# A change to a kernel

A Trainium2 kernel in raw Bass. Each change is traced through the code before it is run; then its result is given, and at the end why.

## The inputs

From the reference program:

~~~python
D_MODEL = 1024
BATCH = 1
SEQ = 512
DEPTH = 2
DEC_BATCH = 8
DEC_SEQ = 1
PAST_LEN = 512
PAGE_SIZE = 128
DEPTH_A = DEPTH // 2
DEPTH_B = DEPTH - DEPTH_A
A_HEAD = 64
A_HEADS = D_MODEL // A_HEAD
LORA_DECAY = 64
LORA_AAA = 64
LORA_MV = 32
LORA_GATE = 160
LNX_EPS = 64e-5
WINDOWS = (128, 512, 2048)
DILATIONS = (1, 4, 16)
N_GROUPS_B = len(WINDOWS)
B_HEAD = 64
B_HEADS_PER_GROUP = D_MODEL // B_HEAD
B_KV_HEADS = 4
B_REP = B_HEADS_PER_GROUP // B_KV_HEADS
QBLOCK = 128
N_BUCKETS = 32
MAX_DISTANCE = 2048
MOE_GROUPS = 4
MOE_EXPERTS_PER_GROUP = 4
MOE_EXPERTS = MOE_GROUPS * MOE_EXPERTS_PER_GROUP
MOE_TOP_K = 2
MOE_HIDDEN = 512
ALPHA = (2.0 * DEPTH) ** 0.25
BETA = (8.0 * DEPTH) ** -0.25
LN_EPS = 1e-5
kernel_name = 'yoco_rwkv7_dilated_hmoe_step'
~~~

The reference program's inputs, by name, type and shape:

~~~text
x_prompt: float32 [1, 512, 1024]
x_sample: float32 [8, 1, 1024]
state_a_wkv: float32 [1, 8, 16, 64, 64]
state_a_shift: float32 [1, 8, 1024]
cache_kv_g0: float32 [8, 128, 2, 4, 64]
cache_kv_g1: float32 [8, 512, 2, 4, 64]
cache_kv_g2: float32 [8, 512, 2, 4, 64]
ln_g: float32 [2, 2, 1024]
ln_b: float32 [2, 2, 1024]
a_mu: float32 [1, 6, 1024]
a_w_rkv: float32 [1, 3, 1024, 1024]
a_w0: float32 [1, 1024]
a_w1: float32 [1, 1024, 64]
a_w2: float32 [1, 64, 1024]
a_a0: float32 [1, 1024]
a_a1: float32 [1, 1024, 64]
a_a2: float32 [1, 64, 1024]
a_v0: float32 [0, 1024]
a_v1: float32 [0, 1024, 32]
a_v2: float32 [0, 32, 1024]
a_g1: float32 [1, 1024, 160]
a_g2: float32 [1, 160, 1024]
a_k_k: float32 [1, 1024]
a_k_a: float32 [1, 1024]
a_r_k: float32 [1, 16, 64]
a_lnx_g: float32 [1, 1024]
a_lnx_b: float32 [1, 1024]
a_w_o: float32 [1, 1024, 1024]
b_w_kv: float32 [1024, 3, 2, 4, 64]
b_w_q: float32 [1, 1024, 3072]
b_w_o: float32 [1, 1024, 1024]
rel_bias: float32 [32, 48]
moe_w_gc: float32 [2, 1024, 4]
moe_b_gc: float32 [2, 4]
moe_w_gf: float32 [2, 1024, 4, 4]
moe_b_gf: float32 [2, 4, 4]
moe_w_gate: float32 [2, 16, 1024, 512]
moe_w_up: float32 [2, 16, 1024, 512]
moe_w_down: float32 [2, 16, 512, 1024]
~~~

## The kernel

This version passes the check below. Parts that the changes do not touch are left out, as marked.

~~~python
import math
from contextlib import ExitStack
import numpy as np
import concourse.bass as bass
from concourse import mybir
F32 = mybir.dt.float32
I32 = mybir.dt.int32
U32 = mybir.dt.uint32
ACT = mybir.ActivationFunctionType
ALU = mybir.AluOpType
AX = mybir.AxisListType.X
D = 1024
SEQ = 512
REQ = 8
ROWS = SEQ + REQ
TILES = 5
KT = D // 128
HALF = ROWS // 2
HEADS = 16
HD = 64
PAIRS = HEADS // 2
CHUNK = 64
CHUNKS = SEQ // CHUNK
# ... lines 24 to 45 left out
    def add(self, name, a):
        full = np.zeros((128, a.shape[1]), np.float32)
        full[:a.shape[0]] = a
        self.at[name] = (self.n, a.shape[1])
        self.parts.append(full)
        self.n += a.shape[1]
# ... lines 52 to 59 left out
def attention_constants():
    c = Layout()
    i = np.arange(128)
    o0 = [(255 - x, 0 <= 255 - x <= 128) for x in range(384)]
    o1 = [(127 - x, 127 - x >= 0) for x in range(160)]
    o2 = [(127 - x, 127 - x >= 0 and (127 - x) % 4 == 0) for x in range(160)]
    c.add("steps", np.concatenate([bias_rows(o0, 1), bias_rows(o1, 4), bias_rows(o2, 4)], 1))
    d0 = [(128 - x, True) for x in range(128)]
    d2 = [(32 - x, True) for x in range(32)]
    own = [(0, True)] * 3
    c.add("decsteps", np.concatenate([bias_rows(d0, 1), bias_rows(d0, 4), bias_rows(d2, 16), bias_rows(own, 1)], 1))
    rq = (i % 32) // 4
    c.add("ownmask", np.tile(np.where(rq[:, None] == np.arange(8)[None], 0.0, NEG).astype(np.float32), (1, 3)))
    return c
def constants():
    c = Layout()
    i = np.arange(128)
    same = (i[:, None] // 64 == i[None, :] // 64).astype(np.float32)
    c.add("ident", np.eye(128, dtype=np.float32))
    c.add("headsum", same)
    c.add("center", np.eye(128, dtype=np.float32) - same / 64)
# ... lines 81 to 87 stand in the diff
    odd = np.block([[strict, incl], [np.zeros((64, 64), np.float32), incl]])
    c.add("gmask", np.concatenate([even, odd], 1))
    c.add("first", np.repeat((np.arange(SEQ) % CHUNK != 0).astype(np.float32)[None], 128, 0))
    c.add("ones", np.ones((128, 128), np.float32))
    c.add("earlier", (i[:, None] < i[None, :]).astype(np.float32))
    c.add("rank16", np.repeat(np.arange(16, 0, -1, dtype=np.float32)[None], 128, 0))
    c.add("valid", np.stack([(np.arange(128) < tile_rows(t)) for t in range(TILES)], 1).astype(np.float32))
    c.add("tileno", np.repeat(np.repeat(np.arange(WORK, dtype=np.float32), EXPERTS)[None], 128, 0))
    c.add("pairno", np.repeat(2.0 * np.arange(WORK // 2, dtype=np.float32)[None], 128, 0))
    c.add("rowno", (i[:, None] + 128 * np.arange(TILES)[None]).astype(np.float32))
    return c
class Core:
    def __init__(self, nc, stack, io):
        self.nc, self.io, self.stack = nc, io, stack
        self.names = 0
        self.layout = constants()
        self.banks = [stack.enter_context(nc.psum_tensor(f"bank{i}", [128, 512], F32)) for i in range(8)]
        self.const = self.sb(stack, "const", [128, self.layout.n])
# ... lines 106 to 128 left out
    def c(self, name, rows=128):
        at, n = self.layout.at[name]
        return self.const[0:rows, at:at + n]
    def att(self, table, name, rows=128):
# ... lines 133 to 153 left out
class Feed:
    def __init__(self, core, chunks):
        self.core, self.chunks, self.first = core, chunks, core.issued
    def upto(self, sp, used_here):
        want = min(self.core.used_at_block + used_here + RING - self.first, len(self.chunks))
        while self.core.issued - self.first < want:
            view, src = self.chunks[self.core.issued - self.first]
            self.core.load_chunk(sp, view, src)
def to_feature_major(core, rows, feats, feed=None, wait=None):
    nc, ps = core.nc, core.banks
    turned, copied = core.sem("turned"), core.sem("turn_copied")
    core.used_at_block = core.used
    with nc.Block() as block:
        @block.sync
        def _(sp):
            if feed:
                feed.upto(sp, 0)
        @block.tensor
        def _(pe):
            for b in range(2 * TILES):
                tile, half = divmod(b, 2)
# ... lines 175 to 183 left out
        def _(dve):
            for b in range(2 * TILES):
                tile, half = divmod(b, 2)
                n = tile_rows(tile)
                dve.wait_ge(turned, b + 1)
                src = ps[b % 8][:, :].rearrange("p (q t) -> p q t", q=4)[:, :, 0:n]
                dve.tensor_copy(feats[:, 4 * half:4 * half + 4, tile * 128:tile * 128 + n], src).then_inc(copied, 1)
def load_inputs(core, xrows, vecs, scope):
# ... lines 192 to 195 left out
    with nc.Block() as block:
        @block.sync
        def _(sp):
            sp.dma_start(core.const[:], io["const"]).then_inc(got, 16)
            for t in range(4):
                sp.dma_start(xrows[:, t, :], io["x_prompt"][0, t * 128:(t + 1) * 128, :]).then_inc(got, 16)
            sp.dma_start(xrows[0:REQ, 4, :], io["x_sample"].rearrange("b s d -> (b s) d")).then_inc(got, 16)
        @block.scalar
        def _(act):
            act.dma_start(vrows[0:48, :], io["a_mu"][0].rearrange("c (k p) -> (c k) p", p=128)).then_inc(got, 16)
            at = 48
            for name in ("a_w0", "a_a0", "a_k_k", "a_k_a", "a_r_k", "a_lnx_g", "a_lnx_b"):
                src = io[name][0]
                src = src.rearrange("(k a) b -> k (a b)", a=2) if name == "a_r_k" else src.rearrange("(k p) -> k p", p=128)
                act.dma_start(vrows[at:at + 8, :], src).then_inc(got, 16)
                at += 8
        @block.tensor
        def _(pe):
            pe.wait_ge(got, 16 * 14)
            pe.transpose(core.banks[0][:, 0:104], vrows[:, :], core.c("ident", 104)[:, 0:104]).then_inc(turned, 1)
        @block.vector
        def _(dve):
            dve.wait_ge(turned, 1)
            dve.tensor_copy(vecs[:, :], core.banks[0][:, 0:104]).then_inc(copied, 1)
def time_mix_projections(core, x, vecs, out, feed):
    nc, ps, io = core.nc, core.banks, core.io
    with ExitStack() as own:
# ... lines 223 to 234 left out
        core.used_at_block = core.used
        order = [(1, "w"), (4, "a"), (0, "r"), (2, "k"), (3, "v")]
        with nc.Block() as block:
            @block.sync
            def _(sp):
                sp.dma_start(w1, io["a_w1"][0].rearrange("(k p) n -> p k n", p=128)).then_inc(small, 16)
                sp.dma_start(w2, io["a_w2"][0]).then_inc(small, 16)
                sp.dma_start(a1, io["a_a1"][0].rearrange("(k p) n -> p k n", p=128)).then_inc(small, 16)
                sp.dma_start(a2, io["a_a2"][0]).then_inc(small, 16)
                sp.dma_start(shrows, io["state_a_shift"][0].rearrange("r (a b) -> r a b", a=2)).then_inc(shift_landed, 16)
                feed.upto(sp, 12)
# ... lines 246 to 261 left out
            def _(pe):
# ... lines 263 to 270 left out
                for n, (c, name) in enumerate(order):
                    pe.wait_ge(mixed, n + 1)
                    m = mix[n % 2]
                    if name in "wa":
                        first, second, lw = (w1, w2, low) if name == "w" else (a1, a2, low)
# ... lines 276 to 328 left out
def time_mix_keys(core, f, vecs, kk, tmp):
    nc, ps = core.nc, core.banks
    step, sq, sm, rt = core.sem("keys_step"), core.sem("square_ready"), core.sem("sum_ready"), core.sem("root_ready")
    core.used_at_block = core.used
    with nc.Block() as block:
        @block.vector
        def _(dve):
            done = 0
# ... lines 337 to 348 left out
            dve.wait_ge(step, done)
            for kt in range(KT):
                chain(dve.tensor_scalar(tmp[:, kt], f["a"][:, kt], -1.0, vecs[:, 72 + kt:73 + kt], ALU.add, ALU.mult))
            dve.wait_ge(step, done)
# ... lines 353 to 356 left out
        def _(act):
            for kt in range(KT):
                act.wait_ge(step, kt + 1)
                act.activation(tmp[:, kt], kk[:, kt], ACT.Square).then_inc(sq, 1)
# ... lines 361 to 367 left out
        def _(pe):
            for kt in range(KT):
                pe.wait_ge(sq, kt + 1)
                if kt >= 4:
                    pe.wait_ge(step, KT + 2 * (kt - 4) + 2)
                for h in range(2):
                    ins = pe.matmul(ps[2 * (kt % 4) + h][:, 0:HALF], core.c("headsum"), tmp[:, kt, h * HALF:(h + 1) * HALF],
                                    start=True, stop=True)
                ins.then_inc(sm, 1)
def decay_sums(core, w):
    with core.nc.Block() as block:
        @block.vector
        def _(dve):
            for p in range(PAIRS):
                dve.tensor_tensor_scan(w[:, p, 0:SEQ], core.c("first"), w[:, p, 0:SEQ], 0.0, ALU.mult, ALU.add)
def time_mix_chunks(core, f, kk):
    nc, ps = core.nc, core.banks
    with ExitStack() as own:
        ars = [core.sb(own, f"ar{i}", [128, PAIRS, 2, 64]) for i in range(2)]
        assert core.issued - core.used <= RING - 2
        spare = [core.ring[:, (core.issued + i) % RING] for i in range(2)]
        bks = [spare[0][:, 1024 * i:1024 * i + 1024].rearrange("p (q b s) -> p q b s", q=PAIRS, b=2) for i in range(2)]
        exs = [spare[1][:, 1024 * i:1024 * i + 1024].rearrange("p (e q s) -> p e q s", e=2, q=PAIRS) for i in range(2)]
        G = core.sb(own, "G", [128, HEADS, 128])
        NB = core.sb(own, "NB", [128, PAIRS, 128])
# ... lines 393 to 398 stand in the diff
        W = core.sb(own, "W", [128, PAIRS, 64])
        M = core.sb(own, "M", [128, PAIRS, 64])
        S = {n: core.sem(n) for n in (
            "zeroed", "exp_done", "staged", "v_staged", "scores", "score_used", "turned_v", "v_used", "solve_x", "x_masked",
            "solve_d", "tt_new", "t_turned", "t_new", "w_ready", "w_copied", "u_ready", "u_copied", "y_ready",
            "y_copied", "m_ready", "m_new", "m_sum", "bk_copied", "passed")}
# ... lines 405 to 410 stand in the diff
            def _(act):
                def exps(c, b):
                    cols = bass.ds(c * CHUNK, CHUNK)
                    act.activation(exs[b][:, 0], f["w"][:, :, cols], ACT.Exp).then_inc(S["exp_done"], 1)
                    act.activation(exs[b][:, 1], f["w"][:, :, cols], ACT.Exp, scale=-1.0).then_inc(S["exp_done"], 1)
                def chunk(c, half, last=False):
                    cols = bass.ds(c * CHUNK, CHUNK)
                    if not last:
                        act.wait_ge(S["m_new"], c + 1)
                        act.sem_inc(S["passed"], 1)
                        exps(c + 1, 1 - half)
                    act.wait_ge(S["scores"], 3 * c + 3)
                    for b in range(2):
                        ins = act.activation(BK[:, 4 * b:4 * b + 4], ps[B_banks[b]][:, :].rearrange("p (q e) -> p q e", q=4), ACT.Copy)
                    ins.then_inc(S["bk_copied"], 1)
# ... lines 426 to 435 stand in the diff
                act.sem_inc(S["y_copied"], 1)
                exps(0, 0)
                with act.Fori(0, CHUNKS // 2 - 1) as i:
                    chunk(2 * i, 0)
                    chunk(2 * i + 1, 1)
                chunk(CHUNKS - 2, 0)
                chunk(CHUNKS - 1, 1, last=True)
            @block.vector
            def _(dve):
                dve.memset(M[:, :, :], 0.0).then_inc(S["zeroed"], 1)
                dve.memset(Z[:, :, :], 0.0).then_inc(S["zeroed"], 1)
                dve.memset(NB[:, :, :], 0.0).then_inc(S["zeroed"], 1)
# ... lines 448 to 470 stand in the diff
                    Gr = G[:, :, :].rearrange("p (q e) s -> p q e s", e=2)
                    gm = core.c("gmask").rearrange("p (e s) -> p e s", e=2)
                    for b in range(4):
                        hp, q = b % 2, b // 2
                        dve.tensor_tensor(Gr[:, 4 * q:4 * q + 4, hp], ps[b][:, :].rearrange("p (q s) -> p q s", q=4),
                                          gm[:, hp:hp + 1, :].to_broadcast([128, 4, 128]), ALU.mult).then_inc(S["score_used"], 1)
                    dve.wait_ge(S["scores"], 3 * c + 2)
                    for hp in range(2):
                        rows = slice(64 * hp, 64 * hp + 64)
                        dve.tensor_copy(NB[rows, :, 64 * hp:64 * hp + 64],
                                        ps[4 + hp][rows, :].rearrange("p (q s) -> p q s", q=8)).then_inc(S["score_used"], 1)
                    dve.wait_ge(S["score_used"], 8 * c + 6)
                    dve.tensor_tensor(X[:, :, :], NB[:, :, :], core.c("level0").rearrange("p (o s) -> p o s", o=1).to_broadcast([128, 8, 128]),
                                      ALU.mult).then_inc(S["score_used"], 1)
                    dve.wait_ge(S["score_used"], 8 * c + 7)
                    dve.tensor_tensor(T[:, :, :], X[:, :, :], core.c("ident").rearrange("p (o s) -> p o s", o=1).to_broadcast([128, 8, 128]),
                                      ALU.add).then_inc(S["score_used"], 1)
                    dve.wait_ge(S["turned_v"], c + 1)
                    for b in range(2):
                        src = ps[b][:, :].rearrange("p (q e i) -> p q e i", q=4, e=2)
# ... lines 491 to 513 stand in the diff
                    for b in range(2):
                        dve.wait_ge(S["u_ready"], 2 * c + b + 1)
                        for hp in range(2):
                            rows = slice(64 * hp, 64 * hp + 64)
                            dve.tensor_copy(Zr[rows, 4 * b:4 * b + 4, hp],
                                            ps[(1, 5)[b]][rows, 0:256].rearrange("p (q i) -> p q i", q=4)).then_inc(S["u_copied"], 1)
                    dve.wait_ge(S["m_ready"], c + 1)
                    dve.tensor_tensor(M[:, :, :], ps[3][:, :].rearrange("p (q i) -> p q i", q=8), M[:, :, :], ALU.add).then_inc(S["m_sum"], 1)
# ... lines 522 to 535 stand in the diff
                    ar, bk = ars[half], bks[half]
                    pe.wait_ge(S["staged"], 7 * c + 7)
                    pe.wait_ge(S["y_copied"], c + 1)
                    pe.wait_ge(S["m_sum"], c + 1)
                    for b in G_banks:
                        hp, q = b % 2, b // 2
                        rows = slice(64 * hp, 64 * hp + 64)
                        for j in range(4):
                            p = 4 * q + j
                            ins = pe.matmul(ps[b][:, j * 128:(j + 1) * 128], bk[rows, p, :, :], ar[rows, p, :, :], start=True, stop=True)
                    ins.then_inc(S["scores"], 1)
                    for hp in range(2):
                        rows = slice(64 * hp, 64 * hp + 64)
                        for p in range(PAIRS):
                            ins = pe.matmul(ps[4 + hp][rows, p * 64:(p + 1) * 64], ar[rows, p, 0, :], bk[rows, p, hp, :],
                                            start=True, stop=True)
                    ins.then_inc(S["scores"], 1)
                    for p in range(PAIRS):
                        ins = pe.transpose(ps[6 + p // 4][:, (p % 4) * 128:(p % 4) * 128 + 128], bk[:, p, :, :], core.c("ident"))
                    ins.then_inc(S["scores"], 1)
                    pe.wait_ge(S["v_staged"], 2 * c + 2)
                    pe.wait_ge(S["score_used"], 8 * c + 8)
                    for p in range(PAIRS):
                        ins = pe.transpose(ps[p // 4][:, (p % 4) * 128:(p % 4) * 128 + 128], vv[:, p, :, :], core.c("ident"))
                    ins.then_inc(S["turned_v"], 1)
                    for b in range(2):
                        for j in range(4):
                            ins = pe.transpose(ps[2 + b][:, j * 128:(j + 1) * 128], T[:, 4 * b + j], core.c("ident"))
                        ins.then_inc(S["t_turned"], 1)
                    pe.wait_ge(S["v_used"], c + 1)
                    pe.wait_ge(S["bk_copied"], c + 1)
                    for level in range(1, 6):
                        for b in range(2):
                            if level == 1:
                                pe.wait_ge(S["t_new"], 10 * c + b + 1)
# ... lines 571 to 588 stand in the diff
                    pe.sem_inc(S["passed"], 1)
                    for p in range(PAIRS):
                        for hp, rows in enumerate(HALVES):
                            o = ps[(0, 4)[p // 4]][rows, p % 4 * 64:p % 4 * 64 + 64]
                            pe.matmul(o, ar[rows, p, 0, :], M[rows, p], start=True, stop=False)
                            ins = pe.matmul(o, G[:, 2 * p + hp, 0:64], Z[:, 2 * p + hp, :], start=False, stop=True)
                        if p % 4 == 3:
                            ins.then_inc(S["w_ready"], 1)
                    for p in range(PAIRS):
                        for hp in range(2):
                            rows = slice(64 * hp, 64 * hp + 64)
                            pe.matmul(ps[2][rows, p * 64:(p + 1) * 64], M[rows, p], ar[rows, p, 1, :], start=p == 0, stop=False)
                    pe.wait_ge(S["tt_new"], 10 * c + 10)
                    for p in range(PAIRS):
                        if p % 4 == 0:
                            pe.wait_ge(S["w_copied"], 2 * c + p // 4 + 1)
                        ins = pe.matmul(ps[(1, 5)[p // 4]][:, p % 4 * 64:p % 4 * 64 + 64], Tt[:, p], W[:, p], start=True, stop=True)
                        if p % 4 == 3:
                            ins.then_inc(S["u_ready"], 1)
                    for p in range(PAIRS):
                        if p % 4 == 0:
                            pe.wait_ge(S["u_copied"], 4 * c + p // 2 + 2)
                            pe.sem_inc(S["passed"], 1)
# ... lines 612 to 620 left out
                    ins.then_inc(S["m_ready"], 1)
                pe.wait_ge(S["zeroed"], 3)
# ... lines 623 to 625 left out
        done = core.sem("state_turned")
        copied, stored = core.sem("state_copied"), core.sem("state_stored")
        Sout = X[0:64, :, :]
        with nc.Block() as block:
            @block.tensor
            def _(pe):
                for p in range(PAIRS):
                    ins = pe.transpose(ps[p // 4][0:64, (p % 4) * 128:(p % 4) * 128 + 128], M[:, p], core.c("ident"))
                ins.then_inc(done, 1)
            @block.vector
            def _(dve):
                dve.wait_ge(done, 1)
                for b in range(2):
                    ins = dve.tensor_copy(Sout[:, 4 * b:4 * b + 4], ps[b][0:64, :].rearrange("p (q s) -> p q s", q=4))
                    ins.then_inc(copied, 1)
            @block.sync
            def _(sp):
                sp.wait_ge(copied, 2)
                out = core.io["wkv_prompt"][0, 0].rearrange("h i j -> i h j")
                sp.dma_start(out, Sout.rearrange("i q (e j) -> i (q e) j", e=2)).then_inc(stored, 16)
                sp.wait_ge(stored, 16)
def time_mix_requests(core, f, kk):
    nc, ps, io = core.nc, core.banks, core.io
# ... lines 649 to 652 left out
    core.used_at_block = core.used
    with ExitStack() as own:
        rows = core.sb(own, "step_rows", [REQ, 6, D])
        with nc.Block() as block:
            @block.tensor
            def _(pe):
                for n, (_, src) in enumerate(names):
                    if n >= 4:
                        pe.wait_ge(copied, 2 * (n - 3))
                    for kt in range(KT):
                        b = 2 * (n % 4) + kt // 4
                        ins = pe.transpose(ps[b][0:REQ, (kt % 4) * 128:(kt % 4 + 1) * 128], src[:, kt, SEQ:ROWS], core.c("ident"))
                    ins.then_inc(turned, 1)
            @block.scalar
            def _(act):
                for n, (name, _) in enumerate(names):
                    act.wait_ge(turned, n + 1)
                    for h in range(2):
                        act.activation(rows[:, n, h * 512:(h + 1) * 512], ps[2 * (n % 4) + h][0:REQ, :],
                                       ACT.Exp if name == "w" else ACT.Copy).then_inc(copied, 1)
            @block.sync
            def _(sp):
                for n in range(6):
                    sp.wait_ge(copied, 2 * n + 2)
                    sp.dma_start(vec_dram[n], rows[:, n, :]).then_inc(stored, 16)
                sp.wait_ge(stored, 96)
# ... lines 679 to 721 left out
            def _(pe):
                pe.wait_ge(back, 16)
                for kt in range(KT):
                    ins = pe.transpose(ps[0][:, kt * 8:kt * 8 + 8], yrows[0:REQ, kt * 128:(kt + 1) * 128], core.c("ident")[0:REQ, 0:REQ])
                ins.then_inc(turned2, 1)
def time_mix_gate(core, x, vecs, f, kk):
    nc, ps, io = core.nc, core.banks, core.io
    y, yc, var, r, k, v = f["w"], f["a"], kk, f["r"], f["k"], f["v"]
    core.used_at_block = core.used
# ... lines 731 to 795 left out
    with nc.Block() as block:
        @block.sync
        def _(sp):
            sp.dma_start(shrows, io["state_a_shift"][0]).then_inc(small, 16)
            sp.dma_start(g1, io["a_g1"][0].rearrange("(k p) n -> p k n", p=128)).then_inc(small, 16)
            sp.dma_start(g2a, io["a_g2"][0, 0:128]).then_inc(small, 16)
            sp.dma_start(g2b, io["a_g2"][0, 128:160]).then_inc(small, 16)
        @block.vector
        def _(dve):
# ... lines 805 to 813 left out
            for mt in range(KT):
                dve.wait_ge(mm, mt + 1)
                for h in range(2):
                    cols = slice(h * HALF, (h + 1) * HALF)
# ... lines 818 to 820 left out
        def _(act):
            act.wait_ge(lw, 1)
            for h in range(2):
                cols = slice(h * HALF, (h + 1) * HALF)
                act.activation(low_a[:, cols], ps[h][:, 0:HALF], ACT.Sigmoid).then_inc(lw, 1)
                act.activation(low_b[:, cols], ps[2 + h][0:32, 0:HALF], ACT.Sigmoid).then_inc(lw, 1)
        @block.tensor
        def _(pe):
# ... lines 829 to 840 left out
            for mt in range(KT):
                if mt >= 4:
                    pe.wait_ge(ev, mt - 3)
                for h in range(2):
                    o, cols = ps[2 * (mt % 4) + h][:, 0:HALF], slice(h * HALF, (h + 1) * HALF)
# ... lines 846 to 849 left out
    nc, ps = core.nc, core.banks
    mm, ev = core.sem("out_product"), core.sem("out_added")
    core.used_at_block = core.used
    with nc.Block() as block:
        @block.sync
        def _(sp):
            feed.upto(sp, 4)
# ... lines 857 to 871 left out
        def _(dve):
            for job in range(4 * TILES):
                q, t = divmod(job, TILES)
                n = tile_rows(t)
                dve.wait_ge(mm, job + 1)
                r = rows[0:n, t, q * 256:(q + 1) * 256]
                dve.scalar_tensor_tensor(r, r, ALPHA, ps[job % 8][0:n, 0:256], ALU.mult, ALU.add).then_inc(ev, 1)
def norm_rows(core, rows, layer, which, stores):
    nc, io = core.nc, core.io
    with ExitStack() as own:
# ... lines 882 to 888 left out
        with nc.Block() as block:
            @block.scalar
            def _(act):
                act.dma_start(gain[:, :], io["ln_g"][layer, which:which + 1, :].to_broadcast([128, D])).then_inc(got, 16)
                act.dma_start(shift[:, :], io["ln_b"][layer, which:which + 1, :].to_broadcast([128, D])).then_inc(got, 16)
                for t in range(TILES):
                    n = tile_rows(t)
                    act.wait_ge(ag, 2 * t + 2)
                    act.activation(mv[0:n, t, 2:3], mv[0:n, t, 3:4], ACT.Ln).then_inc(root, 1)
                    act.wait_ge(root, 2 * t + 1)
                    act.activation(mv[0:n, t, 2:3], mv[0:n, t, 2:3], ACT.Exp, scale=-0.5).then_inc(root, 1)
# ... lines 900 to 919 left out
            def _(pool):
                pool.wait_ge(got, 32)
                for t in range(TILES):
                    n = tile_rows(t)
                    pool.wait_ge(scaled, t + 1)
                    pool.tensor_tensor(rows[0:n, t, :], rows[0:n, t, :], shift[0:n, :], ALU.add).then_inc(final, 1)
            @block.sync
            def _(sp):
                count = 0
                for t in range(TILES):
                    sp.wait_ge(final, t + 1)
                    for dst in stores(t):
                        sp.dma_start(dst, rows[0:tile_rows(t), t, :]).then_inc(out, 16)
                        count += 16
                if count:
                    sp.wait_ge(out, count)
# ... lines 936 to 940 left out
        def _(sp):
            for t in range(4):
                sp.dma_start(rows[:, t, :], io["x_prompt"][0, t * 128:(t + 1) * 128, :]).then_inc(got, 16)
            sp.dma_start(rows[0:REQ, 4, :], io["x_sample"].rearrange("b s d -> (b s) d")).then_inc(got, 16)
            sp.wait_ge(got, 80)
            sp.dma_start(io["shift_prompt"][0], rows[127:128, 3, :]).then_inc(got, 16)
            sp.dma_start(io["shift_sample"][0], rows[0:REQ, 4, :]).then_inc(got, 16)
            sp.wait_ge(got, 112)
# ... lines 949 to 956 left out
def route(core, x, layer, plan):
    nc, ps, io = core.nc, core.banks, core.io
    slot_map = core.dram("slot_map", [(WORK) * 128, 1])
    with ExitStack() as own:
# ... lines 961 to 977 left out
        ex, rk = core.sem("route_exp"), core.sem("ranks")
        zr, zst, scat, mp, mt = core.sem("zeroed"), core.sem("map_zeroed"), core.sem("map_scattered"), core.sem("map_landed"), core.sem("map_turned")
        count = {"n": 0}
        steps = {}
        with nc.Block() as block:
            @block.sync
            def _(sp):
                sp.dma_start(wr[:, :, 0:4], io["moe_w_gc"][layer].rearrange("(k p) g -> p k g", p=128)).then_inc(got, 16)
                sp.dma_start(wr[:, :, 4:20], io["moe_w_gf"][layer].rearrange("(k p) g e -> p k (g e)", p=128)).then_inc(got, 16)
                sp.dma_start(br[:, 0:4], io["moe_b_gc"][layer:layer + 1].to_broadcast([128, 4])).then_inc(got, 16)
                sp.dma_start(br[:, 4:20], io["moe_b_gf"][layer:layer + 1].rearrange("o g e -> o (g e)").to_broadcast([128, 16])).then_inc(got, 16)
# ... lines 989 to 993 left out
            def _(dve):
# ... lines 995 to 1034 left out
                dve.wait_ge(ex, 2)
# ... lines 1036 to 1068 left out
            def _(act):
                act.wait_ge(d, steps["group_logits"])
                act.activation(g[:, :, 2], g[:, :, 1], ACT.Exp).then_inc(ex, 1)
                act.wait_ge(d, steps["pair_logit"])
                act.activation(s[:, :, 7:8], s[:, :, 5:6], ACT.Exp).then_inc(ex, 1)
            @block.tensor
            def _(pe):
# ... lines 1076 to 1091 left out
                pe.transpose(ps[7][:, 0:WORK], mapped[:, :], core.c("ident")[0:WORK, 0:WORK]).then_inc(mt, 1)
# ... lines 1093 to 1102 left out
def expert_tiles(core, layer, plan, results, feed=None):
    nc, ps, io = core.nc, core.banks, core.io
    with ExitStack() as own:
# ... lines 1106 to 1115 left out
        g1, passed = core.sem("gated"), core.sem("passed")
        yd, yc, ys = core.sem("down"), core.sem("down_copied"), [core.sem(f"down_stored{i}") for i in range(2)]
        landed, slot_free = [core.sem(f"expert_weights_landed{j}") for j in range(RING)], core.sem("expert_slot_free")
        core.used_at_block = core.used
# ... lines 1120 to 1125 left out
        with nc.Block() as block:
# ... lines 1127 to 1140 left out
            def _(pool):
                def gather(i, b):
                    pool.tensor_copy(idx[b][:, :], plan["source"][:, bass.ds(2 * i + b, 1)]).then_inc(ix, 1)
                    pool.wait_ge(ix, 2 * i + b + 1)
                    pool.sem_inc(passed, 1)
                    pool.indirect_dma_start(out=xg[b][:, :], out_offset=None, in_=core.table,
                                            in_offset=bass.IndirectOffsetOnAxis(ap=idx[b][:, 0:1], axis=0)).then_inc(gat[b], 16)
# ... lines 1148 to 1158 left out
            def _(pe):
# ... lines 1160 to 1196 left out
                pe.sem_inc(slot_free, RING)
# ... lines 1198 to 1204 left out
            def _(act):
                act.sem_inc(yc, 2)
                for b in range(2):
                    act.sem_inc(ys[b], 16)
                pairs = in_use(act)
                with act.Fori(0, STEPS) as i:
                    with act.If(i < pairs):
                        for b in range(2):
# ... lines 1213 to 1215 left out
                            for m in range(2):
# ... lines 1217 to 1219 left out
                                act.activation(yo[b][:, m * 512:(m + 1) * 512], ps[5 + m][:, :], ACT.Copy).then_inc(yc, 1)
                            act.wait_ge(yc, 2 * w + 4)
                            act.dma_start(results[bass.ds(128 * w, 128), :], yo[b][:, :]).then_inc(ys[b], 16)
                    with act.Else():
                        for b in range(2):
                            act.dma_start(results[bass.ds(128 * (2 * i + b), 128), :], yo[b][:, :]).then_inc(ys[b], 16)
# ... lines 1226 to 1228 left out
            def _(dve):
                def take(b, w, halves=(0, 1)):
                    for half in halves:
                        dve.wait_ge(xt, 2 * w + half + 1)
                        dve.tensor_copy(xT[b][:, 4 * half:4 * half + 4], ps[half][:, :].rearrange("p (q t) -> p q t", q=4)).then_inc(xc, 1)
# ... lines 1234 to 1250 left out
def combine_rows(core, rows, plan, results, feed=None):
    nc = core.nc
    with ExitStack() as own:
        a = [core.sb(own, f"pair{i}", [128, 2, D]) for i in range(2)]
        gat, d, used = [core.sem(f"pair_gathered{i}") for i in range(2)], core.sem("combine"), core.sem("pair_used")
        core.used_at_block = core.used
        with nc.Block() as block:
            @block.sync
            def _(sp):
                if feed:
                    feed.upto(sp, 0)
            @block.gpsimd
            def _(pool):
                for t in range(TILES):
                    n = tile_rows(t)
                    if t >= 2:
                        pool.wait_ge(used, t - 1)
                    for k in range(2):
                        pool.indirect_dma_start(out=a[t % 2][0:n, k, :], out_offset=None, in_=results,
                                                in_offset=bass.IndirectOffsetOnAxis(ap=plan["slots"][0:n, k, t:t + 1], axis=0)).then_inc(gat[t % 2], 16)
# ... lines 1271 to 1284 left out
def moe(core, rows, x, layer, stores, next_chunks=None):
# ... lines 1286 to 1297 left out
def shared_kv(core, x, feed, kF, v0, vcl, vnew, bias):
    nc, ps, io = core.nc, core.banks, core.io
    outs = (io["kv_g0_prompt"], io["kv_g1_prompt"], io["kv_g2_prompt"])
    souts = (io["kv_g0_sample"], io["kv_g1_sample"], io["kv_g2_sample"])
    core.used_at_block = core.used
    with ExitStack() as own:
# ... lines 1304 to 1306 left out
        with nc.Block() as block:
            @block.gpsimd
            def _(pool):
                bias.store(pool)
            @block.sync
            def _(sp):
                feed.upto(sp, 6)
                sp.wait_ge(st, 16 * 12)
                for g in range(2):
                    for c in range(4):
                        src = outs[1 + g][0].rearrange("(i c) s n d -> c i s (n d)", c=4)[c, :, 1, :]
                        sp.dma_start(vcl[:, g, c, :], src).then_inc(vl, 16)
                sp.wait_ge(vl, 128)
# ... lines 1320 to 1345 left out
            def _(act):
# ... lines 1347 to 1352 left out
                for g in range(3):
                    for t in range(TILES):
                        if g == 0 and t < 3:
                            continue
                        src = kv[0:tile_rows(t), t, g * 512:(g + 1) * 512]
                        if t == 4:
                            dst = souts[g].rearrange("r o s n d -> r (o s n d)")
                        else:
                            at = 0 if g == 0 else t * 128
                            dst = outs[g][0].rearrange("t s n d -> t (s n d)")[at:at + 128, :]
# ... lines 1363 to 1377 left out
def query_projection(core, x, feed, qF):
    nc, ps = core.nc, core.banks
    mm, ev = core.sem("q_product"), core.sem("q_copied")
    core.used_at_block = core.used
    with nc.Block() as block:
        @block.sync
        def _(sp):
            feed.upto(sp, 12)
# ... lines 1386 to 1401 left out
        def _(act):
            for job in range(24):
# ... lines 1404 to 1407 left out
                first, second = (ps[2 * (job % 4) + h] for h in range(2))
# ... lines 1409 to 1412 left out
def request_attention(core, own, ac, qF, kF, vnew, rel, z):
    nc, ps, io = core.nc, core.banks, core.io
# ... lines 1415 to 1422 left out
    A = core.sb(own, "A", [128, 312])
    sm = core.sb(own, "sm", [128, 4])
    PT = core.sb(own, "PT", [128, 3, 128])
# ... lines 1426 to 1428 left out
    s2, ex, pt, pv, rr = core.sem("dec_turned"), core.sem("dec_exp"), core.sem("dec_probs_turned"), core.sem("dec_out"), core.sem("rel_spread")
    steps = {}
    with nc.Block() as block:
        @block.sync
        def _(sp):
            for g, every in enumerate((1, 4, 16)):
                for r in range(REQ):
                    src = caches[g][r].rearrange("(k e) s n d -> e k (s n d)", e=every)[0]
                    if g == 2 and r == 0:
                        sp.wait_ge(kt_, 4)
                    sp.dma_start(keys[g % 2][0:nk[g], r, :], src[:, 0:256]).then_inc(got[g], 16)
                    sp.dma_start(values[0:nk[g], g, r, :], src[:, 256:512]).then_inc(got[g], 16)
        @block.vector
        def _(dve):
            done = 0
# ... lines 1444 to 1455 left out
            for i in range(12):
# ... lines 1457 to 1460 left out
                src = ps[2 + i % 2][:, :].rearrange("p (q k) -> p q k", q=4)[:, :, 0:nk[g]]
# ... lines 1462 to 1464 left out
            for nb in range(2):
                src = ps[nb][:, 0:192].rearrange("p (g a c) -> p g a c", g=3, a=2)
# ... lines 1467 to 1490 left out
            for lo in range(2):
                dst = z[64 * lo:64 * lo + 64, :, SEQ:ROWS].rearrange("d (n h) q -> d n h q", h=2)
                step(dve.tensor_tensor(dst, a[:, lo], b[:, lo], ALU.add))
        @block.scalar
        def _(act):
            act.wait_ge(d, steps["max"])
            act.activation(A[:, :], A[:, :], ACT.Exp, bias=sm[:, 1:2], accum_out=sm[:, 2:3]).then_inc(ex, 1)
        @block.tensor
        def _(pe):
# ... lines 1500 to 1523 left out
            dst = core.att(ac, "decsteps", 33)
# ... lines 1525 to 1560 left out
class BiasTables:
    def __init__(self, core, ac, rel):
        self.core, self.ac, self.rel = core, ac, rel
# ... lines 1564 to 1572 left out
        for g, (lo, hi, _) in enumerate(self.parts):
# ... lines 1574 to 1578 left out
        for g, (lo, hi, _) in enumerate(self.parts):
            dve.tensor_copy(self.v[:, lo:hi], self.core.banks[g][0:HEADS, 0:hi - lo])
    def store(self, pool):
        for g, (lo, hi, _) in enumerate(self.parts):
            src = self.v[:, lo:hi].rearrange("h (o x) -> h o x", o=1).to_broadcast([HEADS, 32, hi - lo])
# ... lines 1584 to 1596 left out
def prompt_attention(core, own, qF, kF, v0, vcl, bias, z):
    nc, ps = core.nc, core.banks
    AB = 3
    A = [core.sb(own, f"A{i}", [128, 512]) for i in range(AB)]
    m = core.sb(own, "m", [128, 8, 4])
    PT = [core.sb(own, f"PT{i}", [128, 4, 128]) for i in range(2)]
    S = {k: core.sem(k) for k in ("scores", "biased", "max_ready", "neg", "exps", "recip", "scaled", "turned", "pt_copied", "out_ready", "out_copied")}
# ... lines 1604 to 1608 left out
    with nc.Block() as block:
        @block.sync
        def _(sp):
            bias.load(sp, landed)
        @block.tensor
        def _(pe):
            def scores(u):
# ... lines 1616 to 1639 left out
            def out(u):
# ... lines 1641 to 1645 left out
                o, p, cols = ps[5 + u % 2][0:HD, 0:128], PT[u % 2], slice(64 * n, 64 * n + 64)
# ... lines 1647 to 1661 left out
        def _(dve):
# ... lines 1663 to 1680 left out
            def keep(u):
                n, c, j = tiles[u]
                dve.wait_ge(S["out_ready"], u + 1)
                src = ps[5 + u % 2][0:HD, 0:128].rearrange("d (i h l) -> d l h i", h=2, l=2)
                for lo in range(2):
                    dst = z[64 * lo:64 * lo + 64, 2 * n:2 * n + 2, c + 128 * j:c + 128 * j + 128:4]
# ... lines 1687 to 1695 left out
        def _(pool):
            for u in range(U):
                lo, hi = lohi(tiles[u][2])
                a = A[u % AB]
                pool.wait_ge(S["recip"], u + 1)
                pool.tensor_scalar(a[:, lo:hi], a[:, lo:hi], m[:, u % 8, 3:4], 1.0, ALU.mult, ALU.mult).then_inc(S["scaled"], 1)
        @block.scalar
        def _(act):
# ... lines 1704 to 1708 left out
            def copy(u):
# ... lines 1710 to 1715 left out
                src = ps[3 + u % 2][:, :].rearrange("p (k q) -> p k q", k=4)
# ... lines 1717 to 1724 left out
    rows = core.sb(scope, "rows", [128, TILES, D])
# ... lines 1726 to 1728 left out
        def _(sp):
            for t in range(TILES):
                sp.dma_start(rows[0:tile_rows(t), t, :], core.table[t * 128:t * 128 + tile_rows(t), :]).then_inc(back, 16)
            sp.wait_ge(back, 80)
# ... lines 1733 to 1750 left out
                def _(sp):
                    sp.dma_start(ac[1][:, :], io["att_const"]).then_inc(got, 16)
                    sp.dma_start(rel[0:32, :, :], io["rel_bias"].rearrange("b (g h) -> b g h", g=3)).then_inc(got, 16)
                @block.tensor
                def _(pe):
                    pe.wait_ge(got, 32)
                    pe.wait_ge(one, 1)
                    bias.products(pe, made)
                @block.vector
                def _(dve):
                    dve.memset(rel[32:33, :, :], 1.0).then_inc(one, 1)
                    bias.evacuate(dve, made)
# ... lines 1763 to 1777 left out
def program(nc, io):
    with ExitStack() as st:
        core = Core(nc, st, io)
# ... lines 1781 to 1784 left out
        with ExitStack() as s1:
# ... lines 1786 to 1794 left out
            with ExitStack() as s2:
                kk = core.sb(s2, "kk", [128, KT, ROWS])
# ... lines 1797 to 1803 left out
                rows = core.sb(s2, "rows", [128, TILES, D])
# ... lines 1805 to 1836 left out
def kernel(**inputs):
# ... lines 1838 to 1844 left out
    for name, a in given.items():
        arrays[f"in_{name}"] = a
        io[name] = nc.dram_tensor(f"in_{name}", a.shape, mybir.dt.from_np(a.dtype), kind="ExternalInput").ap()
    for name, shape in OUTS:
        io[name] = nc.dram_tensor(f"out_{name}", shape, F32, kind="ExternalOutput").ap()
# ... lines 1850 to 1852 left out
~~~

## The check

Each version is built for the chip and then run in the instruction-level simulator with its race detector on. The run must end, and the outputs must be finite and agree with the reference within bounds. A version can fail by a data race, a semaphore race, a deadlock, NaN or inf, wrong values, a read of memory that it has not written, or a refusal by the build. The simulator fills memory that was never written with NaN and refuses most reads of bytes that still belong to an earlier tile.

## Change 1, to the kernel above

~~~diff
--- before.py
+++ after.py
@@ -81,7 +81,7 @@
     for level in range(6):
         size = 1 << level
         m = (i[:, None] // (2 * size) == i[None, :] // (2 * size)) & (i[:, None] // size % 2 == 1) & (i[None, :] // size % 2 == 0)
-        c.add(f"level{level}", (m if level == 0 else m.T).astype(np.float32))
+        c.add(f"level{level}", (m if level == 0 else m.T[:, i // size % 2 == 1]).astype(np.float32))
     s, t = np.arange(64)[:, None], np.arange(64)[None, :]
     strict, incl = (s < t).astype(np.float32), (s <= t).astype(np.float32)
     even = np.block([[np.zeros((64, 64), np.float32), incl], [strict, incl]])
@@ -393,6 +393,7 @@
         T = core.sb(own, "T", [128, PAIRS, 128])
         Tt = core.sb(own, "Tt", [128, PAIRS, 128])
         X = core.sb(own, "X", [128, PAIRS, 128])
+        Xh = X[:, 0:4, :].rearrange("p q (e s) -> p (q e) s", e=2)
         vv = Tt[:, :, :].rearrange("p q (e t) -> p q e t", e=2)
         BK = core.sb(own, "BK", [128, PAIRS, 128])
         Z = core.sb(own, "Z", [128, HEADS, 64])
@@ -405,6 +406,8 @@
         core.used_at_block = core.used
         Zr = Z[:, :, :].rearrange("p (q e) i -> p q e i", e=2)
         HALVES = (slice(0, 64), slice(64, 128))
+        flat = lambda a, b: a[:, 4 * b:4 * b + 4].rearrange("p q s -> p (q s)")
+        blocks = lambda a, level, second: a.rearrange("p (n u s) -> p n u s", u=2, s=1 << level)[:, :, second, :]
         G_banks, N_banks, B_banks = (0, 1, 2, 3), (4, 5), (6, 7)
         with nc.Block() as block:
             @block.scalar
@@ -426,10 +429,12 @@
                     for level in range(5):
                         for b in range(2):
                             act.wait_ge(S["t_turned"], 10 * c + 2 * level + b + 1)
-                            dst = Tt if level == 0 else T
-                            bank = (2, 3)[b] if level == 0 else (4, 5)[b]
-                            act.activation(dst[:, 4 * b:4 * b + 4], ps[bank][:, :].rearrange("p (q e) -> p q e", q=4),
-                                           ACT.Copy).then_inc(S["t_new"], 1)
+                            if level == 0:
+                                dst, src = flat(Tt, b), ps[2 + b][:, :]
+                            else:
+                                dst = blocks(flat(T, b), level, 0)
+                                src = ps[4 + b][:, 0:256].rearrange("p (n s) -> p n s", s=1 << level)
+                            act.activation(dst, src, ACT.Copy).then_inc(S["t_new"], 1)
                     act.wait_ge(S["y_ready"], c + 1)
                     act.sem_inc(S["passed"], 1)
                     act.activation(f["w"][:, :, cols], ps[2][:, :].rearrange("p (q e) -> p q e", q=8), ACT.Copy).then_inc(S["y_copied"], 1)
@@ -448,23 +453,8 @@
                 dve.wait_ge(S["zeroed"], 3)
                 dve.sem_inc(S["m_new"], 1)
                 dve.sem_inc(S["m_sum"], 1)
-                def staging(c, h):
-                    ar, bk, ex, cols = ars[h], bks[h], exs[h], bass.ds(c * CHUNK, CHUNK)
-                    yield dve.tensor_scalar(ar[:, :, 0, 0:1], kk[:, :, bass.ds(c * CHUNK, 1)], -1.0, None, ALU.mult)
-                    yield dve.scalar_tensor_tensor(ar[:, :, 0, 1:CHUNK], kk[:, :, bass.ds(c * CHUNK + 1, CHUNK - 1)], -1.0,
-                                                   ex[:, 0, :, 0:CHUNK - 1], ALU.mult, ALU.mult)
-                    yield dve.tensor_tensor(ar[:, :, 1], f["r"][:, :, cols], ex[:, 0], ALU.mult)
-                    for hp, (b, k) in enumerate(((0, 1), (1, 0))):
-                        rows = slice(64 * hp, 64 * hp + 64)
-                        yield dve.tensor_tensor(bk[rows, :, b], f["a"][rows, :, cols], ex[rows, 1], ALU.mult)
-                        yield dve.tensor_tensor(bk[rows, :, k], f["k"][rows, :, cols], ex[rows, 1], ALU.mult)
-                def chunk(c, half, last=False):
+                def chunk(c, half):
                     cols, ex = bass.ds(c * CHUNK, CHUNK), exs[half]
-                    todo = staging(c + 1, 1 - half) if not last else iter(())
-                    def stage_ahead():
-                        for ins in todo:
-                            ins.then_inc(S["staged"], 1)
-                            break
                     dve.tensor_copy(vv[:, :, 0], f["v"][:, :, cols]).then_inc(S["v_staged"], 1)
                     dve.tensor_copy(vv[:, :, 1], f["v"][:, :, cols]).then_inc(S["v_staged"], 1)
                     dve.wait_ge(S["scores"], 3 * c + 1)
@@ -491,23 +481,17 @@
                         dve.tensor_copy(Zr[64:128, 4 * b:4 * b + 4, 0], src[64:128, :, 0])
                         ins = dve.tensor_copy(Zr[0:64, 4 * b:4 * b + 4, 1], src[0:64, :, 1])
                     ins.then_inc(S["v_used"], 1)
-                    if not last:
-                        dve.wait_ge(S["exp_done"], 2 * c + 4)
                     for level in range(1, 6):
-                        mask = core.c(f"level{level}").rearrange("p (o s) -> p o s", o=1).to_broadcast([128, 4, 128])
+                        mask = core.c(f"level{level}").rearrange("p (o s) -> p o s", o=1).to_broadcast([128, 4, 64])
                         for b in range(2):
-                            quad = slice(4 * b, 4 * b + 4)
                             dve.wait_ge(S["solve_x"], 10 * c + 2 * (level - 1) + b + 1)
-                            dve.tensor_tensor(X[:, quad], ps[b][:, :].rearrange("p (q s) -> p q s", q=4), mask,
+                            dve.tensor_tensor(Xh[:, 4 * b:4 * b + 4], ps[b][:, 0:256].rearrange("p (q s) -> p q s", q=4), mask,
                                               ALU.mult).then_inc(S["x_masked"], 1)
-                        stage_ahead()
                         for b in range(2):
-                            quad = slice(4 * b, 4 * b + 4)
+                            new = blocks(flat(Tt, b), level, 1)
                             dve.wait_ge(S["solve_d"], 10 * c + 2 * (level - 1) + b + 1)
-                            dve.tensor_tensor(Tt[:, quad], ps[6 + b][:, :].rearrange("p (q s) -> p q s", q=4), Tt[:, quad],
+                            dve.tensor_tensor(new, ps[6 + b][:, 0:256].rearrange("p (n s) -> p n s", s=1 << level), new,
                                               ALU.add).then_inc(S["tt_new"], 1)
-                        if level < 5:
-                            stage_ahead()
                     for b in range(2):
                         dve.wait_ge(S["w_ready"], 2 * c + b + 1)
                         dve.tensor_copy(W[:, 4 * b:4 * b + 4], ps[(0, 4)[b]][:, 0:256].rearrange("p (q i) -> p q i", q=4)).then_inc(S["w_copied"], 1)
@@ -522,14 +506,25 @@
                     dve.wait_ge(S["m_sum"], c + 2)
                     dve.tensor_tensor(M[:, :, :], M[:, :, :], ex[:, 0, :, 63:64].to_broadcast([128, 8, 64]), ALU.mult).then_inc(S["m_new"], 1)
                     dve.wait_ge(S["y_copied"], c + 2)
-                dve.wait_ge(S["exp_done"], 2)
-                for ins in staging(0, 0):
-                    ins.then_inc(S["staged"], 1)
-                with dve.Fori(0, CHUNKS // 2 - 1) as i:
+                with dve.Fori(0, CHUNKS // 2) as i:
                     chunk(2 * i, 0)
                     chunk(2 * i + 1, 1)
-                chunk(CHUNKS - 2, 0)
-                chunk(CHUNKS - 1, 1, last=True)
+            @block.gpsimd
+            def _(pool):
+                def stage(c, h):
+                    ar, bk, ex, cols = ars[h], bks[h], exs[h], bass.ds(c * CHUNK, CHUNK)
+                    pool.wait_ge(S["exp_done"], 2 * c + 2)
+                    pool.tensor_scalar(ar[:, :, 0, 0:1], kk[:, :, bass.ds(c * CHUNK, 1)], -1.0, 1.0, ALU.mult, ALU.mult).then_inc(S["staged"], 1)
+                    pool.scalar_tensor_tensor(ar[:, :, 0, 1:CHUNK], kk[:, :, bass.ds(c * CHUNK + 1, CHUNK - 1)], -1.0,
+                                              ex[:, 0, :, 0:CHUNK - 1], ALU.mult, ALU.mult).then_inc(S["staged"], 1)
+                    pool.tensor_tensor(ar[:, :, 1], f["r"][:, :, cols], ex[:, 0], ALU.mult).then_inc(S["staged"], 1)
+                    for hp, (b, k) in enumerate(((0, 1), (1, 0))):
+                        rows = slice(64 * hp, 64 * hp + 64)
+                        pool.tensor_tensor(bk[rows, :, b], f["a"][rows, :, cols], ex[rows, 1], ALU.mult).then_inc(S["staged"], 1)
+                        pool.tensor_tensor(bk[rows, :, k], f["k"][rows, :, cols], ex[rows, 1], ALU.mult).then_inc(S["staged"], 1)
+                with pool.Fori(0, CHUNKS // 2) as i:
+                    stage(2 * i, 0)
+                    stage(2 * i + 1, 1)
             @block.tensor
             def _(pe):
                 def chunk(c, half):
@@ -571,18 +566,19 @@
                             else:
                                 pe.wait_ge(S["tt_new"], 10 * c + 2 * (level - 2) + b + 1)
                             for j in range(4):
-                                ins = pe.matmul(ps[b][:, j * 128:(j + 1) * 128], NB[:, 4 * b + j], Tt[:, 4 * b + j], start=True, stop=True)
+                                ins = pe.matmul(ps[b][:, j * 64:(j + 1) * 64], NB[:, 4 * b + j], blocks(Tt[:, 4 * b + j], level, 1), start=True, stop=True)
                             ins.then_inc(S["solve_x"], 1)
                             if level > 1:
                                 for j in range(4):
-                                    ins = pe.transpose(ps[4 + b][:, j * 128:(j + 1) * 128], Tt[:, 4 * b + j], core.c("ident"))
+                                    ins = pe.matmul(ps[4 + b][:, j * 64:(j + 1) * 64], Tt[:, 4 * b + j],
+                                                    blocks(core.c("ident"), level - 1, 0), start=True, stop=True)
                                 ins.then_inc(S["t_turned"], 1)
                         for b in range(2):
                             pe.wait_ge(S["x_masked"], 10 * c + 2 * (level - 1) + b + 1)
                             if level > 1:
                                 pe.wait_ge(S["t_new"], 10 * c + 2 * (level - 1) + b + 1)
                             for j in range(4):
-                                ins = pe.matmul(ps[6 + b][:, j * 128:(j + 1) * 128], T[:, 4 * b + j], X[:, 4 * b + j], start=True, stop=True)
+                                ins = pe.matmul(ps[6 + b][:, j * 64:(j + 1) * 64], T[:, 4 * b + j], Xh[:, 4 * b + j], start=True, stop=True)
                             ins.then_inc(S["solve_d"], 1)
                     pe.wait_ge(S["x_masked"], 10 * c + 10)
                     pe.wait_ge(S["m_new"], c + 1)
~~~

### Trace

1. The hunks, in order.
   - Constants: `level1`..`level5` shrink from 128 to 64 columns. `level0` keeps 128.
   - `Xh`: a view of the first half of `X`, [128, 8, 64].
   - `flat`, `blocks`: view helpers.
   - ACT: level 0 copies into `flat(Tt, b)`. Later levels copy 256 columns of bank 4+b into even blocks of `T`, with `t_new`.
   - DVE: staging and its `exp_done` waits go. The mask and add work on 64 columns per pair. The loop becomes one Fori over 4 trips.
   - Pool: new `stage`, which reads `exs`, `kk` and `f`, writes `ars` and `bks`, waits `exp_done` and increments `staged`.
   - PE: the solve matmuls use 64 columns in banks b, 4+b and 6+b, and the transpose becomes a matmul against columns of `ident`.

2. Constants. The mask `m.T` is 1 where the row block is even, the column block odd and both lie in one double block. `m.T[:, i // size % 2 == 1]` keeps 64 columns, and every dropped column is zero. `Layout.add` takes its width from `a.shape[1]`, and `core.c` returns that width, so `to_broadcast([128, 4, 64])` fits. The T formation still reads `level0` at 128 columns. Closed.

3. Does `blocks` select the same columns in the same order? On `Tt[:, p]` at level 1, s=2 and n=32, so odd blocks give columns 2,3,6,7,…: 64 in rising order. Level 3 has s=8, n=8. Level 5 has s=32, n=2: columns 32..63 and 96..127. The boolean selection of the mask gives the same order. On `flat(Tt, b)`, 512 wide, level 1 gives n=128 and 128*2=256 elements; `ps[6 + b][:, 0:256]` splits into n=128, s=2. Since 128 is a multiple of 2s, no block crosses a pair. Columns match.

4. Is the restricted product enough? The old update was Tt += TᵀX with X = mask·(NBᵀTt). X has nonzero columns only in odd blocks, so TᵀX has them only there. Adding to those 64 columns is the whole update. Even-block rows alone become nonzero there, because Tt is block diagonal at that size.

5. Is the partial refresh of `T` enough? After PE level L-1, Tt changed in even rows and odd columns of size 1<<(L-1), so T changed in odd rows and even columns. PE at level L forms `Tt` transposed times `blocks(core.c("ident"), level - 1, 0)`, which is those even columns of T. ACT's index is one behind: index 1 serves PE level 2, s=2; index 4 serves PE level 5, s=16; PE's `level - 1` is 1 and 4. ACT's destination has 512/(2s) blocks and its source 256/s, equal. Unrefreshed columns keep values from the full `T` that DVE writes each chunk. Correct.

6. Operands. Could a [128, n, s] moving operand with a [128, 64] output be refused? The scores matmul pairs `ar[rows, p, :, :]`, three-dimensional, with a flat 128-column output, so element counts are what must agree. All operands are F32 with dim 0 as partition. Each output, at 64 fp32 columns, lies within a bank; four fill columns 0..255. Every matmul is its own `start=True, stop=True` group; the Trainium skill's PSUM page says the clear touches bits, not data, so neighbouring results survive.

7. `Xh` aliasing. b=0 uses X pairs 0..1 and b=1 pairs 2..3: disjoint. Could the level 1 mask overwrite X while T is being formed? PE waits `score_used` 8c+8, which the T instruction supplies, before any solve, and DVE waits `solve_x`. Across levels, DVE's waits on both `solve_d` values precede the next `Xh` write. PE reads `Xh[:, 4*b+j]`, the same halves, after `x_masked`. Closed.

8. Counts and banks of the solve. `solve_x`, `x_masked`, `solve_d`, `tt_new`, `t_turned` and `t_new` still get 10 per chunk (t_turned: 2 at level 0, then 2 at each of levels 2..5). Level 2, c=0: ACT waits t_turned 3, 4 and PE waits t_new 3, 4. Bank 4+b is rewritten only after PE's earlier wait on `t_new`. Bank b is rewritten after `tt_new`, which follows the DVE mask read. Bank 6+b is rewritten after `x_masked` of the new level, later on DVE than the old add. Ordered.

9. Pool staging, values. Seven increments per chunk match PE's `7 * c + 7`. The first stage waits `exp_done` 2, supplied by `exps(0, 0)`. A middle one, c=3, waits 8: exps for chunks 0..3 give exactly 8. The last, c=7, waits 16; ACT's chunk 6 issues `exps(7, 1)`. The Fori covers 4 trips, so c runs 0..7. The seven operands equal the removed ones; the added `1.0, ALU.mult` changes nothing.

10. Can Pool overwrite `ars[h]` or `bks[h]` while PE reads chunk c? stage(c+2) waits `exp_done` 2c+6, whose activations ACT issues in chunk c+1 after `m_new` c+2. With the initial increment, that value comes from DVE's last M update of chunk c, which waits `m_sum`, and so `m_ready` c+1. PE attaches `m_ready` to a matmul after its ar and bk reads, and the skill's TensorE page states that matmuls complete in program order. Ordered.

11. Can ACT overwrite `exs[h]` for c+2 while Pool reads it for c? PE waits all seven of chunk c before scores; DVE then reaches `m_new` c+2, which ACT awaits. DVE's read of `ex[:, 0, :, 63:64]` is that same instruction. Its RAW edge, formerly the removed `exp_done` wait, now runs exp_done, staged, scores `3 * c + 1`. Could Pool count chunk c+1 into chunk c? The skill gives GpSimd as strict FIFO per core, and an instruction completes only when all eight cores do, so the later seven cannot stand for the earlier ones.

12. Pool's inputs. `f["r"]`, `f["a"]`, `f["k"]` and `kk` are not written in this block; of the `f` tensors ACT writes only `f["w"]`, which Pool does not read. All Pool operands are SBUF. No Pool instruction reads what another Pool one wrote. Is `scalar_tensor_tensor` legal there? The Trainium skill does not say. `tensor_tensor`, `tensor_scalar` and Fori already appear on Pool. This remains a small build risk.

13. Deadlock: stage(c+1) needs ACT chunk c, which needs the end of DVE chunk c-1. PE chunk c needs only stage(c). DVE's last chunk has no exp wait left. No cycle.

14. No certain fault emerges. The riskiest new access is Pool's write into `ars` and `bks` two chunks on, closed by `act.wait_ge(S["m_new"], c + 1)` ahead of `exps`. The residual doubt is builder acceptance of the Pool instruction. The forecast is a pass.

Verdict before the run: it passes the check (chance of passing: 83 in 100).

### Result

The version was refused by the build.

~~~text
ValueError: I-1607: Engine Pool is invalid for TensorScalarPtr instruction. Must be DVE. A scalar_tensor_tensor runs only on the Vector engine (DVE), and the compiler refuses the program. Use nc.vector.scalar_tensor_tensor
  line 1797, in program: time_mix_chunks(core, f, kk)
  line 512, in time_mix_chunks: @block.gpsimd
  line 526, in _: stage(2 * i, 0)
  line 518, in stage: pool.scalar_tensor_tensor(ar[:, :, 0, 1:CHUNK], kk[:, :, bass.ds(c * CHUNK + 1, CHUNK - 1)], -1.0,
~~~

## Trying a fix

Step 12 of the trace found it and left it as a small build risk: I-1607 refuses `pool.scalar_tensor_tensor` on `ar[:, :, 0, 1:CHUNK]` in `stage`. A repair needs `-kk * ex` from Pool instructions already used elsewhere, with seven `staged` increments and the dependent read held by a wait.

~~~diff
--- before.py
+++ after.py
@@ -515,7 +515,7 @@
                     ar, bk, ex, cols = ars[h], bks[h], exs[h], bass.ds(c * CHUNK, CHUNK)
                     pool.wait_ge(S["exp_done"], 2 * c + 2)
-                    pool.tensor_scalar(ar[:, :, 0, 0:1], kk[:, :, bass.ds(c * CHUNK, 1)], -1.0, 1.0, ALU.mult, ALU.mult).then_inc(S["staged"], 1)
-                    pool.scalar_tensor_tensor(ar[:, :, 0, 1:CHUNK], kk[:, :, bass.ds(c * CHUNK + 1, CHUNK - 1)], -1.0,
-                                              ex[:, 0, :, 0:CHUNK - 1], ALU.mult, ALU.mult).then_inc(S["staged"], 1)
+                    pool.tensor_scalar(ar[:, :, 0], kk[:, :, cols], -1.0, 1.0, ALU.mult, ALU.mult).then_inc(S["staged"], 1)
+                    pool.wait_ge(S["staged"], 7 * c + 1)
+                    pool.tensor_tensor(ar[:, :, 0, 1:CHUNK], ar[:, :, 0, 1:CHUNK], ex[:, 0, :, 0:CHUNK - 1], ALU.mult).then_inc(S["staged"], 1)
                     pool.tensor_tensor(ar[:, :, 1], f["r"][:, :, cols], ex[:, 0], ALU.mult).then_inc(S["staged"], 1)
                     for hp, (b, k) in enumerate(((0, 1), (1, 0))):
~~~

Negating all 64 columns and then multiplying columns 1..63 by `ex` gives the same values with `tensor_scalar` and `tensor_tensor`. Each chunk still adds seven to `staged`, so `7 * c + 1` counts the negation and every earlier chunk, and the in-place read is ordered. PE still waits for `7 * c + 7`. The remaining risk is a fault in the solve that the refusal hid, such as a rejected strided operand or a race. Chance of passing: 82 in 100.

The patched version failed with a data race.

~~~text
RaceCondition: Serialization hazard (Pool instruction with Q7 core 4 reading SBUF partitions 64-79 then Pool instruction with Q7 core 0 reading SBUF partitions 64-79): the earlier instruction is Pool instruction #8 and engine Pool is only synchronized with Pool instructions through #6 when the current instruction issues; two Q7 cores both reading, or both writing, the same 16 SBUF partitions at the same time can corrupt data and hang the Pool engine (seen on trn2 hardware). Make the Pool engine wait for the earlier instruction's completion before it issues the current one.
Earlier instruction:
I-1613 :  PL TensorTensor out=[dt.float32@ar0_35_set+64:[[1024, 128], [128, 8], [1, 64]]] in=[dt.float32@r_5_set:R[Pool_tmp_1614][[4160, 128], [520, 8], [1, 64]], dt.float32@ring_2_set+10240:[[12288, 128], [1, 512]]] op=AluOpType.mult  update:S[staged_48]++1
Current instruction:
[cut]
~~~

### A second try, on top of the first

The build refusal is gone; this race is another fault that it hid. The printed earlier instruction, I-1613, is #8: the multiply of `f["r"]` into `ar[:, :, 1]` over 128 partitions, where core 4 serves 64-79. The current one is cut, but core 0 on 64-79 fits a `bk` multiply at `hp` 1, since cores count from the start partition 64. Pool is synchronized only through #6, likely the negation, by the wait for `7 * c + 1`. The change set this off by moving both shapes to Pool. The reverse order recurs where the next `stage` uses 128 partitions after `hp` 1. A repair needs completion waits at both crossings: `7 * c + 3 + 2 * hp` before each half, so that no later increment stands for #8, and `7 * c + 7` after the last.

~~~diff
--- before.py
+++ after.py
@@ -520,7 +520,9 @@
                     pool.tensor_tensor(ar[:, :, 1], f["r"][:, :, cols], ex[:, 0], ALU.mult).then_inc(S["staged"], 1)
                     for hp, (b, k) in enumerate(((0, 1), (1, 0))):
+                        pool.wait_ge(S["staged"], 7 * c + 3 + 2 * hp)
                         rows = slice(64 * hp, 64 * hp + 64)
                         pool.tensor_tensor(bk[rows, :, b], f["a"][rows, :, cols], ex[rows, 1], ALU.mult).then_inc(S["staged"], 1)
                         pool.tensor_tensor(bk[rows, :, k], f["k"][rows, :, cols], ex[rows, 1], ALU.mult).then_inc(S["staged"], 1)
+                    pool.wait_ge(S["staged"], 7 * c + 7)
                 with pool.Fori(0, CHUNKS // 2) as i:
                     stage(2 * i, 0)
~~~

Before `hp` 1, five completions are counted, so no 128-partition instruction is still in flight; after it, seven are counted before the next `stage` starts. Every counted increment is issued earlier on Pool itself, so no wait can deadlock, and PE still sees seven per chunk. The run stopped at this hazard early, so a later fault in the narrowed solve, or in another engine's order against Pool, could still show. Chance of passing: 82 in 100.

The patched version passed the check.

The run confirms both the replacement of the refused instruction and the waits as one patch; no run tested a wait alone, and the patched version was not run on a chip. The patch cures the faults for the check but orders more than needed: "at both crossings" names a wait "before each half", yet `hp` 0 uses the same cores on its partitions as #8. Nor is that wait needed for the count: before `hp` 1 Pool has issued exactly `7 * c + 5` increments, so a wait for that count needs all of them and no later one can stand for #8.

## Why change 1 failed

The deciding rule for the refusal comes from the message: a `scalar_tensor_tensor` runs only on the Vector engine. Before the change the operation stood in DVE's `staging`, which protected it.

The refusal hid a second fault, with its own rule. In a Pool compute instruction the Q7 cores are counted from the operand's start partition, so an instruction over all partitions and one that starts at partition 64 give the same 16 partitions to different cores. The Trainium skill's GPSIMD page says that consecutive Pool instructions are not a barrier between the cores, and the race message says that two of them both reading, or both writing, those partitions can corrupt data. No shared bytes are needed. Staging on DVE had no Q7 cores to collide. A wait for the earlier instruction's completion, at each change of start partition that moves partitions to other cores, supplies the order.

On a chip. The build refuses this version, so no program exists and nothing reaches a chip.

The trace in hindsight. Step 12 asked the right question, "Is `scalar_tensor_tensor` legal there?", and then went on to "This remains a small build risk". It leaned on `tensor_tensor` and `tensor_scalar` being on Pool, which says nothing of a third operation. The printed code gave a hint, not a proof: before the change every printed `scalar_tensor_tensor`, in `staging` and in the output projection's `dve.scalar_tensor_tensor(r, r, ALPHA, ...)`, is on DVE. Step 14 named this doubt yet forecast a pass.

Step 11 used the fact that each core is a strict FIFO, but only to defend the count of `staged`. Step 12 looked for a Pool instruction that reads what another wrote. Neither asked which core serves which partitions when `rows` starts at 64 after a product over 128 partitions, and that was the second fault.

Step 12's claim that Fori already appears on Pool cannot be checked: the printed parts of the kernel before the change show it on no Pool block, and parts of Pool blocks are left out. Fori on Pool was not the fault: the patched version keeps `with pool.Fori(0, CHUNKS // 2) as i:`. The patched version also leaves the solve lines of steps 2 to 8 unchanged.

Step 13 says "PE chunk c needs only stage(c)". That holds of Pool's work alone: the chunk also waits for `y_copied` and `m_sum` at `c + 1`, and for others. No deadlock came of this, since the patched run ended.

To carry over. When work moves from the Vector engine to GpSimd, check each operation by name for the new engine: `scalar_tensor_tensor` is allowed on DVE alone. Then check the start partition of each Pool operand against those of every earlier Pool instruction that may still be in flight, not only the one just before it, because a different start can put two Q7 cores on the same partitions unless a completion wait or an explicit drain stands between them.
